# A change to a kernel

A Trainium2 kernel in raw Bass for eight cores. Each change is traced through the code before it is run; then its result is given, and at the end why.

## The inputs

From the reference program:

~~~python
D_MODEL = 1024
BATCH = 32
SEQ = 256
DEPTH = 2
DEC_BATCH = 2
DEC_SEQ = 2048
PAST_LEN = 512
GRID_W = 64
N_MIXERS = 2
N_HEADS = 16
HEAD_DIM = D_MODEL // N_HEADS
N_FOURIER_GROUPS = 4
FOURIER_GROUP = D_MODEL // N_FOURIER_GROUPS
WIN_ROWS_MAX = 8
WIN_COLS = 16
D_FF = -(-8 * D_MODEL // (3 * 256)) * 256
N_FOURIER_LAYERS = (DEPTH + N_MIXERS - 1) // N_MIXERS
N_NA_LAYERS = DEPTH // N_MIXERS
N_NORMS = 4
EPS = 1e-6
Q_BLOCK = 128
NEG_INF = -1e30
def setup_inputs(seed: int = 0) -> dict:
    key = jax.random.key(seed)
    ks = jax.random.split(key, 16)
    f32 = jnp.float32
    n = lambda k, shape, s: (jax.random.normal(k, shape, f32) * s)
    return {
        "x_prompt": n(ks[0], (BATCH, SEQ, D_MODEL), 1.0),
        "x_sample": n(ks[1], (DEC_BATCH, DEC_SEQ, D_MODEL), 1.0),
        "c": n(ks[2], (DEC_BATCH, D_MODEL), 1.0),
        "cache_k": n(ks[3], (DEC_BATCH, N_NA_LAYERS, PAST_LEN, N_HEADS, HEAD_DIM), 1.0),
        "cache_v": n(ks[4], (DEC_BATCH, N_NA_LAYERS, PAST_LEN, N_HEADS, HEAD_DIM), 1.0),
        "c_ctx": n(ks[5], (D_MODEL,), 1.0),
        "ada_w": n(ks[6], (DEPTH, D_MODEL, 6 * D_MODEL), 0.5 * D_MODEL ** -0.5),
        "ada_b": n(ks[7], (DEPTH, 6 * D_MODEL), 0.02),
        "norm_g": 1.0 + n(ks[8], (DEPTH, N_NORMS, D_MODEL), 0.01),
        "fourier_w_out": n(ks[9], (N_FOURIER_LAYERS, D_MODEL, D_MODEL), D_MODEL ** -0.5),
        "na_w_qkv": n(ks[10], (N_NA_LAYERS, D_MODEL, 3 * D_MODEL), D_MODEL ** -0.5),
        "na_rpb": n(ks[11], (N_NA_LAYERS, N_HEADS, 2 * WIN_ROWS_MAX - 1, 2 * WIN_COLS - 1), 0.1),
        "na_w_out": n(ks[12], (N_NA_LAYERS, D_MODEL, D_MODEL), D_MODEL ** -0.5),
        "ffn_w_gate": n(ks[13], (DEPTH, D_MODEL, D_FF), D_MODEL ** -0.5),
        "ffn_w_up": n(ks[14], (DEPTH, D_MODEL, D_FF), D_MODEL ** -0.5),
        "ffn_w_down": n(ks[15], (DEPTH, D_FF, D_MODEL), D_FF ** -0.5),
    }
~~~

## The kernel

This version passes the check below. Parts that the changes do not touch are left out, as marked.

~~~python
import numpy as np
import ml_dtypes
from contextlib import ExitStack
from itertools import chain
import concourse.bass as bass
import concourse.mybir as mybir
from concourse.bass_utils import run_bass_kernel_spmd
F32 = mybir.dt.float32
BF16 = mybir.dt.bfloat16
AF = mybir.ActivationFunctionType
ALU = mybir.AluOpType
D = 1024
# ... lines 13 to 27 left out
    def up(self, key, by=1):
        assert key not in self.seen, (self.name, key)
        self.seen.add(key)
        self.n += by
        self.at[key] = self.n
        return self.sem, by
    def of(self, key):
        if self.counting:
            return self.sem, self.at.get(key, 1)
        return self.sem, self.at[key]
# ... lines 38 to 51 left out
    def tile(self, name):
        return self.tiles[self.number(name)]
    def ended(self, name, sig, key):
        self.end[self.idx.get(name, 0)] = (sig, key)
# ... lines 56 to 64 left out
def emit(nc, T, counting):
# ... lines 66 to 95 left out
    with ExitStack() as st_:
        banks = [st_.enter_context(nc.psum_tensor("ps%d" % i, [128, 512], F32))[:, :] for i in range(8)]
# ... lines 98 to 106 left out
        def ring(name, tiles):
            r = T.setdefault(("ring", name), Ring(len(tiles)))
            r.begin(tiles)
            return r
        MM, SQ, HT, QT, KT, SG, MSB = (sig[n] for n in ("mm", "sq", "hT", "qT", "kT", "sg", "msb"))
        LNV, RSTD, EVA, EVD, PROD, TN, XUP = (sig[n] for n in ("lnv", "rstd", "evA", "evD", "prod", "tn", "xup"))
        BIAS, DVEC, CAS, BBF, FDC, DCF = (sig[n] for n in ("bias", "dvec", "ca", "bbf", "fdc", "dcfix"))
        PT, LNR, REC, OO, STG = (sig[n] for n in ("pT", "lnr", "rec", "oO", "stg"))
        XN, XSQ, XLN, XRS, XAB, XUV, XU, XSC = (sig[n] for n in ("xn", "xsq", "xln", "xrs", "xab", "xuv", "xu", "xsc"))
        CST, SCT, SGD, KTS = sig["cst"], sig["sct"], sig["sgd"], sig["kTs"]
        L_C, L_G, L_B, L_S, L_F, L_XO, L_XH, L_DX, L_BMC, OUT = (
            sig[n] for n in ("l_c", "l_g", "l_b", "l_s", "l_f", "l_xo", "l_xh", "l_dx", "l_bmc", "out"))
        L_XP = [sig["l_xp%d" % i] for i in range(8)]
        L_D = [sig["l_d%d" % i] for i in range(4)]
        ones = sb("ones", 0, (128,))
        dft256 = sb("dft256", 256, (3, 2, 256))
        bmc = sb("bmc", 256, (512,))
        cT = sb("cT", 3328, (8, 2), F32)
        scT = sb("scT", 3392, (8, 2))
        adaB = sb("adaB", 3424, (2, 48), F32)
        gT = sb("gT", 3808, (8, 8), F32)
        scal = sb("scal", 4064, (8,), F32)
        modT = sb("modT", 4096, (4, 48), F32)
        dv = sb("dv", 4864, (4, 32), F32)
        bbf = sb("bbf", 5376, (8,))
        fdc = sb("fdc", 5408, (8,), F32)
        xss = sb("xss", 5472, (24,), F32)
        xln = sb("xln", 5568, (24,), F32)
        xrs = sb("xrs", 5664, (24,), F32)
        xsc = sb("xsc", 5760, (4, 4), F32)
        ident = sb("ident", 5824, (128,))
        O_XP, O_XSO, O_XSH, O_W8, O_WD, O_RS = 6144, 38912, 55296, 64512, 80896, 92160
        O_TN, O_SG, O_SQ, O_A, O_B, O_SA, O_SB, O_ACT = 96256, 102400, 106496, 108544, 124928, 141312, 157696, 166912
        eps_v = scal[:, 2:3]
        Xp = sb("Xp", O_XP, (8, 1024), F32)
        Xso = sb("Xso", O_XSO, (8, 512), F32)
        Xsh = sb("Xsh", O_XSH, (8, 288), F32)
        msb_t = {("p", 0): sb("msb_p0", O_A, (8, 512), F32), ("p", 1): sb("msb_p1", O_B, (8, 512), F32),
                 ("s", 0): sb("msb_s0", O_SA, (8, 512), F32), ("s", 1): sb("msb_s1", O_SB, (8, 288), F32)}
        hT_t = {("p", 0): sb("hT_p0", O_A, (8, 512)), ("p", 1): sb("hT_p1", O_B, (8, 512)),
                ("s", 0): sb("hT_s0", O_SA, (8, 512)), ("s", 1): sb("hT_s1", O_SB, (8, 288))}
        act_t = {"p.0": sb("act_p0", O_ACT, (NFC, 1024)), "s.0": sb("act_s0", O_ACT, (NFC, 800)),
                 "p.1": sb("act_p1", O_ACT, (NFC, 1024)), "s.1": sb("act_s1", O_ACT, (NFC, 512))}
        w8 = ring("w8", [sb("w8_%d" % i, O_W8 + 4096 * i, (2, 8, 128)) for i in range(4)])
        wd = ring("wd", [sb("wd_%d" % i, O_WD + 5632 * i, (NFC, 128)) for i in range(2)])
        wx = ring("wx", [sb("wx%d" % i, O_SB + 4096 * i, (2, 8, 128)) for i in range(2)] +
                  [sb("wx%d" % (2 + i), O_XSH + 4096 * i, (2, 8, 128)) for i in range(2)])
        wdx = ring("wdx", [sb("wdx%d" % i, O_ACT + 22528 + 5632 * i, (NFC, 128)) for i in range(4)])
        rst = ring("rst", [sb("rst%d" % i, O_RS + 2048 * i, (512,), F32) for i in range(2)])
        tn = ring("tn", [sb("tn%d" % i, O_TN + 2048 * i, (512,), F32) for i in range(3)])
        sg = ring("sg", [sb("sg%d" % i, O_SG + 2048 * i, (512,), F32) for i in range(2)])
        sq = ring("sq", [sb("sq%d" % i, O_SQ + 1024 * i, (512,)) for i in range(2)])
        psum = ring("psum", banks[0:4])
# ... lines 160 to 165 stand in the diff
        fT_s = sb("fT_s", O_ACT, (8, 800))
        CA_s = sb("CA_s", O_ACT + 29184, (16, 256))
        U_lo = sb("U_lo", O_XSO, (12, 1024))
        U_hi = sb("U_hi", O_ACT + 8192, (4, 1024))
        stage_at = [O_SA, O_SA + 4096, O_SA + 8192, O_SA + 12288, O_A + 8192, O_A + 12288, O_B + 8192, O_B + 12288,
                    O_SB, O_SB + 4096, O_TN, O_RS, O_SA, O_SA + 4096, O_SA + 8192, O_SA + 12288]
        stage = [sb("stage%d" % i, o, (1024,), F32) for i, o in enumerate(stage_at)]
        fold = sb("fold", O_ACT + 40960, (1024,), F32)
        spare = sb("spare", O_TN + 4096, (1024,))
        dfts = [sb("dfts%d" % i, O_ACT + 16384 + 3200 * i, (4, 400)) for i in range(4)]
        dftx = sb("dftx", O_SG, (4, 400))
        qT_p = sb("qT_p", O_ACT, (8, 1024))
        V_p = sb("V_p", O_ACT + 16384, (8, 1024))
        kT_p = [sb("kT_p0", O_A + 8192, (8, 512)), sb("kT_p1", O_B + 8192, (8, 512))]
        pt_p = ring("pt_p", [sb("pT_p%d" % i, O_ACT + 32768 + 2048 * i, (2, 512)) for i in range(2)])
        stg = ring("stg", [sb("stg%d" % i, (O_ACT + 36864 + 2048 * i) if i < 4 else O_SG + 2048, (512,), F32) for i in range(5)])
        rec_p = ring("rec_p", [sb("rec_p%d" % i, O_SG + 1024 * i, (256,), F32) for i in range(2)])
        qT_s = sb("qT_s", O_XSH, (8, 512))
        kT_s = [sb("kT_s0", O_SA + 8192, (8, 512)), sb("kT_s1", O_SB + 4608, (8, 288))]
        V_s = sb("V_s", O_ACT + 30720, (7, 1024))
        bm = ring("bm", [sb("bm0", O_SA, (3, 512)), sb("bm1", O_SA + 3072, (3, 512)),
                         sb("bm2", O_SB, (3, 512)), sb("bm3", O_B + 12288, (3, 512))])
        ck = ring("ck", [sb("ck0", O_SA + 6144, (512,)), sb("ck1", O_SA + 7168, (512,))])
        cv = ring("cv", [sb("cv0", O_SB + 3072, (4, 128)), sb("cv1", O_XSH + 8192, (4, 128))])
        pt_s = ring("pt_s", [sb("pT_s%d" % i, O_A + 8192 + 2048 * i, (2, 512)) for i in range(4)] +
                    [sb("pT_s%d" % (4 + i), O_B + 8192 + 2048 * i, (2, 512)) for i in range(2)])
        pt_c = sb("pT_c", O_B + 15360, (2, 8, 32))
        rec_s = ring("rec_s", [sb("rec_s%d" % i, O_RS + 2048 * i, (512,), F32) for i in range(2)])
        COND = {"p": 0, "s": 1}
        LAYER = {"f": 0, "0": 0, "a": 1, "1": 1}
        WID = {"p": (512, 512), "s": (512, 288)}
        OFF = (0, 512)
        PREV = {"0": "f", "a": "0", "1": "a", "e": "1"}
        def blks_of(stg_):
            return (0,) if stg_ in ("s.1", "s.e") else (0, 1)
        def outs_of(stg_):
            return (0,) if stg_ in ("s.a", "s.1") else (0, 1)
        def before(stage_):
            return stage_[0] + "." + PREV[stage_[2]]
        def X(g, c, blk):
            if g == "p":
                return Xp[:, c, blk * 512:(blk + 1) * 512]
            return Xsh[:, c] if blk else Xso[:, c]
        def width(g, blk):
            return WID[g][blk]
        def cols(g, blk):
            return slice(OFF[blk], OFF[blk] + WID[g][blk])
        def dvv(l, cd, kind):
            return dv[:, l * 2 + cd, kind * 8:(kind + 1) * 8]
        def mod(l, cd, a, b):
            return modT[:, l * 2 + cd, a:b]
        def gate_vec(stage_):
            l = LAYER[stage_[2]]
            return dvv(l, COND[stage_[0]], 1 if stage_[2] in "fa" else 3)
        def pre_vecs(stage_):
            l, cd = LAYER[stage_[2]], COND[stage_[0]]
            if stage_[2] in "fa":
                return dvv(l, cd, 0), mod(l, cd, 0, 8)
            return dvv(l, cd, 2), mod(l, cd, 24, 32)
        def pre_ring(nxt, blk):
            if nxt == "p.f":
                return ot if blk else st
            return sc if nxt == "s.1" else st
        def post_ring(blk):
            return ot if blk else st
        def landed(r, pre, name):
            return sig["%s_%d" % (pre, r.number(name))].of(name)
        def mod_units(l, part):
            return [(l, part, j) for j in MODJ]
        def u_tile(P, kind, q):
            i = (P * 2 + kind) * 4 + q
            return U_lo[:, i] if i < 12 else U_hi[:, i - 12]
        def norm_steps(nxt, two):
            return 31 if two else 22
        def local_parts(u):
            if u == 4:
                return ((0, 0, 0, 0, 256), (0, 384, 256, 256, 512))
            if u == 5:
                return ((0, 128, 0, 0, 384), (1, 0, 384, -1, -1))
            return ((0, 256, 0, 128, 512), (1, 128, 384, 384, 512))
        def halo_cols(ap):
            return ap.rearrange("p (r c) -> p r c", c=32)[:, :, 24:32]
        def corner_cols(ap):
            return ap.rearrange("p (r c) -> p r c", c=32)[:, 12:16, 24:32]
        def up_ring(stg_, fc):
            return (wx, "wx") if stg_ == "s.1" and fc % 2 else (w8, "w8")
        def down_ring(stg_, dc):
            return (wdx, "wdx") if stg_ == "s.1" and 2 <= dc < 6 else (wd, "wd")
        def nothing(n):
            for _ in range(n):
                yield
        def sparse(gen, k):
            for _ in gen:
                for _ in range(k):
                    yield
        MODS1 = mod_units(1, 0) + mod_units(1, 1)
        QUARTERS = (("c", 0), ("c", 1), ("t", 0), ("c", 2), ("t", 1), ("c", 3), ("t", 2), ("t", 3))
        def at_groups(gen, where, count):
            def step():
                if count[0] in where:
                    next(gen, None)
                count[0] += 1
            return step
        ACT_FOLD = (16, 19, 22, 25, 28, 31, 40, 43, 46, 52, 54, 56)
        DVE_FOLD = (24, 28, 32, 36, 40, 44) + tuple(range(48, 58))
        def start_steps(ml0, np0):
            count = [0]
            def step():
                if count[0] % 2 == 0:
                    next(ml0, None)
                if count[0] >= 4:
                    next(np0, None)
                count[0] += 1
            return step
        def qkv_step(nb, at, vb, share):
            def step():
                next(nb, None)
                if vb:
                    for _ in range(share):
                        next(at, None)
            return step
        def key_step(at):
            count = [0]
            def step():
                for _ in range(2 - count[0] % 2):
                    next(at, None)
                count[0] += 1
            return step
        def pe_program(pe):
            def open_in(r, name):
                b = r.take(name)
                ev = r.before(name)
                if ev:
                    pe.wait_ge(*ev)
                return b
            def mods(units):
                for n0 in units:
                    n = ("mod",) + n0
                    wt = w8.take(n)
                    b = open_in(sc, n)
# ... lines 306 to 315 left out
            def post_stat(stg_, c, blk):
                x = (stg_, "post", blk)
                w = width(stg_[0], blk)
                b = open_in(post_ring(blk), x) if c == 0 else post_ring(blk).tile(x)
# ... lines 320 to 323 left out
            def pre_stat(stg_, c, blk):
                x = (stg_, "pre", blk)
                w = width(stg_[0], blk)
                r = pre_ring(stg_, blk)
                b = open_in(r, x) if c == 0 else r.tile(x)
# ... lines 329 to 345 left out
            def ffn_up(stg_, step):
# ... lines 347 to 349 left out
                def group(fc, wt, half, blk):
                    n = ("gu"[half], stg_, fc, blk)
                    b = open_in(psum, n)
# ... lines 353 to 379 left out
            def ffn_down(stg_, step):
# ... lines 381 to 383 left out
                for dc in range(8):
                    nd = ("dw", stg_, dc)
                    r, pre = down_ring(stg_, dc)
                    wt = r.take(nd)
                    for blk in blks:
                        n = ("m", stg_, dc, blk)
                        b = open_in(psum, n)
                        w = width(g, blk)
                        pe.wait_ge(*landed(r, pre, nd))
# ... lines 393 to 403 left out
            def project(stg_, src, waits, step):
                prior = None
                for jp in range(4):
                    n8 = ("pw", stg_, jp)
                    wt = w8.take(n8)
                    for a in range(2):
                        oc = 2 * jp + a
                        for blk in outs_of(stg_):
                            n = ("m", stg_, oc, blk)
                            b = open_in(psum, n)
# ... lines 414 to 431 left out
            def over_channels(q, step):
                for tc in range(8):
                    n = ("cd", q, tc)
                    b = open_in(psum, n)
# ... lines 436 to 443 left out
            def over_tokens(q, step):
                pe.wait_ge(*EVA.of(("cd", q, 6)))
                pe.wait_ge(*EVD.of(("cd", q, 7)))
                for lh in range(2):
                    for blk in range(2):
                        n = ("dft", "p", 2 * q + lh, blk)
                        b = open_in(psum, n)
# ... lines 451 to 458 left out
            def dft_s(step):
                pe.wait_ge(*L_DX.of("dftx"))
                for P in range(2):
                    for t in range(2):
# ... lines 463 to 467 left out
                        for dc in range(8):
                            n = ("dft", "s", P, t, dc)
                            b = open_in(psum, n)
# ... lines 471 to 476 left out
            def channel(step):
                n = ("fdc", "s")
                b = open_in(psum, n)
# ... lines 480 to 489 left out
                for blk in range(2):
                    w = width("s", blk)
                    for oc in range(8):
                        q, lh = oc // 2, oc % 2
                        n = ("ch", blk, oc)
                        b = open_in(psum, n)
# ... lines 496 to 508 left out
            def heads(stg_, jp, fresh, step):
# ... lines 510 to 512 left out
                for a in range(2):
                    oc = 2 * jp + a
                    for blk in ((0, 1) if oc >= 8 else outs_of(stg_)):
                        n = ("qk", stg_, oc, blk)
                        b = open_in(psum, n)
                        w = width(g, blk)
                        pe.wait_ge(*landed(w8, "w8", n8))
                        for ic in range(8):
                            if blk in fresh:
                                pe.wait_ge(*HT.of((stg_, blk, ic)))
                            m = pe.matmul(b[:, 0:w], lhsT=wt[:, a, ic], rhs=hT_t[g, blk][:, ic], start=ic == 0, stop=ic == 7)
                        fresh.discard(blk)
                        m.then_inc(*MM.up(n))
                        step()
                w8.ended(n8, MM, n)
            def values(stg_, vb, step):
                g = stg_[0]
                n8 = ("vw", stg_, vb)
                wt = w8.take(n8).rearrange("p a b c -> p (a b c)").rearrange("p (d n) -> p d n", d=8)
                for tc in range(8 if g == "p" else 7):
                    n = ("v", stg_, vb, tc)
                    b = open_in(psum, n)
                    blk, o = tc // 4, (tc % 4) * 128
                    rows = min(128, width(g, blk) - o)
                    pe.wait_ge(*landed(w8, "w8", n8))
                    for dc in range(8):
                        m = pe.matmul(b[0:rows, 0:256], lhsT=hT_t[g, blk][:, dc, o:o + rows], rhs=wt[:, dc],
                                      start=dc == 0, stop=dc == 7)
                    m.then_inc(*MM.up(n))
                    step()
                w8.ended(n8, MM, n)
            def attend_p():
                def scores(x):
                    _, seq, hp = x
                    blk, so = seq // 2, (seq % 2) * 256
                    pe.wait_ge(*KT.of(("p.a", hp, blk)))
                    pe.wait_ge(*QT.of(("p.a", hp, blk)))
                    b0 = open_in(sc, x + (0,))
                    b1 = open_in(sc, x + (1,))
                    for kc in range(2):
                        for h, b in ((0, b0), (1, b1)):
                            po = h * 64
                            m = pe.matmul(b[:, kc * 256:(kc + 1) * 256],
                                          lhsT=kT_p[blk][po:po + 64, hp, so + kc * 128:so + (kc + 1) * 128],
                                          rhs=qT_p[po:po + 64, hp, seq * 256:(seq + 1) * 256], start=True, stop=True)
# ... lines 558 to 564 stand in the diff
                    for h in range(2):
                        pe.wait_ge(*PT.of(x + (h,)))
                    for kc in range(2):
                        for h in range(2):
                            po = h * 64
                            pe.matmul(b[po:po + 64, 0:256], lhsT=V_p[:, seq * 2 + kc, hp * 128 + po:hp * 128 + po + 64],
                                      rhs=pT[:, h, kc * 256:(kc + 1) * 256], start=kc == 0, stop=False, skip_group_check=True)
                    for kc in range(2):
                        for h in range(2):
                            po = h * 64
                            m = pe.matmul(b[po:po + 64, 256:512], lhsT=ones[:, 0:64],
                                          rhs=pT[:, h, kc * 256:(kc + 1) * 256], start=False, stop=kc == 1,
# ... lines 577 to 582 stand in the diff
                        for hp in (2 * vb, 2 * vb + 1):
                            scores(("p", seq, hp))
                            if prior:
                                weigh(prior)
                            prior = ("p", seq, hp)
                            yield
                            yield
                            yield
                weigh(prior)
                yield
            def attend_s():
                pe.wait_ge(*CST.of("ident"))
                pe.wait_ge(*L_BMC.of("bmc"))
                pe.wait_ge(*KTS.of((7, 1)))
                pe.wait_ge(*QT.of(("s.a", 7, 0)))
                for h in range(2):
                    po = h * 64
                    b = open_in(sc, ("cor", h))
                    pe.matmul(b[0:32, 0:256], lhsT=ident[0:32, 0:32], rhs=bmc[0:32, h * 256:(h + 1) * 256], start=True, stop=False,
                              skip_group_check=True)
                    for hp in range(8):
                        m = pe.matmul(b[0:32, hp * 32:(hp + 1) * 32], lhsT=kT_s[1][po:po + 64, hp, 256:288],
                                      rhs=corner_cols(qT_s[po:po + 64, hp]), start=False, stop=hp == 7, skip_group_check=True)
                    m.then_inc(*MM.up(("cor", h)))
                yield
                def scores(hp, u):
                    x = ("s", hp, u)
                    b = [open_in(sc, x + (0,)), open_in(sc, x + (1,))]
                    if u == 0:
                        pe.wait_ge(*landed(ck, "ck", hp))
                    if u < 4:
                        for h in range(2):
                            po = h * 64
                            m = pe.matmul(b[h], lhsT=ck.tile(hp)[po:po + 64, u * 128:(u + 1) * 128], rhs=qT_s[po:po + 64, hp],
                                          start=True, stop=True)
                        m.then_inc(*MM.up(("sc",) + x))
                        if u == 3:
                            ck.ended(hp, MM, ("sc",) + x)
                        return
                    for h in range(2):
                        if u == 4:
                            pe.wait_ge(*landed(bm, "bm", (hp, h)))
                        pe.matmul(b[h], lhsT=ident, rhs=bm.tile((hp, h))[:, u - 4], start=True, stop=False, skip_group_check=True)
                    for kt, ko, c0, q0, q1 in local_parts(u):
                        for h in range(2):
# ... lines 628 to 637 left out
                def weigh(hp, u):
                    x = ("s", hp, u)
                    pT = pt_s.tile(x)
                    if u == 0:
                        o = open_in(ot, ("s", hp))
                        d = open_in(st, ("s", hp))
# ... lines 644 to 647 left out
                    else:
                        o, d = ot.tile(("s", hp)), st.tile(("s", hp))
# ... lines 650 to 751 left out
            def out_p(blk):
                yield OO.of(("p", 3, 7))
            project("p.a", lambda ic, blk: qT_p[:, ic, cols("p", blk)], out_p, lambda: None)
# ... lines 755 to 763 left out
            def out_s(blk):
                yield OO.of(("s", 7, 1))
# ... lines 766 to 777 left out
        def act_program(act):
            def rstd_of(x):
# ... lines 780 to 785 left out
                if x[1] == "post":
# ... lines 787 to 791 left out
                act.activation(out=t, in_=r.tile(x)[:, 0:w], func=AF.Ln, bias=eps_v, scale=1.0 / D).then_inc(*LNV.up(x))
                r.ended(x, LNV, x)
                act.wait_ge(*LNV.of(x))
                act.activation(out=t, in_=t, func=AF.Exp, scale=-0.5).then_inc(*RSTD.up(x))
            def norm(nxt):
# ... lines 797 to 801 left out
                for blk in bl:
                    rstd_of((prev, "post", blk))
# ... lines 804 to 809 left out
                def square(blk, c):
                    x = (nxt, "pre", blk)
                    act.wait_ge(*XUP.of((prev, blk, c)))
                    act.activation(out=hT_t[g, blk][:, c], in_=X(g, c, blk), func=AF.Square).then_inc(*SQ.up(x + (c,)))
                def shift(blk, c):
                    x = (nxt, "pre", blk, c)
# ... lines 816 to 819 left out
                for k in range(1, (31 if two else 22)):
# ... lines 821 to 824 left out
                    if k == 12:
                        rstd_of((nxt, "pre", 0))
                    if k == 21 and two:
                        rstd_of((nxt, "pre", 1))
# ... lines 829 to 833 left out
            def evac_m(stg_, oc, blk):
                n = ("m", stg_, oc, blk)
                x = (stg_, "post", blk, oc)
# ... lines 837 to 885 left out
            def first_norm():
                bvec = pre_vecs("p.f")[1]
                for c in range(8):
                    act.wait_ge(*L_XP[c].of(c))
                    for blk in range(2):
                        act.activation(out=hT_t["p", blk][:, c], in_=X("p", c, blk), func=AF.Square).then_inc(
                            *SQ.up(("p.f", "pre", blk, c)))
                for blk in range(2):
                    rstd_of(("p.f", "pre", blk))
                for c in range(8):
                    for blk in range(2):
                        x = ("p.f", "pre", blk, c)
# ... lines 898 to 901 left out
            def prep_s():
                for q in range(4):
# ... lines 904 to 912 left out
                    act.activation(out=xln[:, i:i + 4], in_=xss[:, i:i + 4], func=AF.Ln, bias=eps_v, scale=1.0 / D).then_inc(
# ... lines 914 to 956 left out
                            act.activation(out=fT_s[:, oc, cols("s", blk)], in_=psum.tile(n)[:, 0:width("s", blk)],
                                           func=AF.Copy).then_inc(*EVA.up(n))
                            if blk == 1:
                                psum.ended(n, EVA, n)
                        step()
            def heads(stg_, jp, step):
                g = stg_[0]
                for a in range(2):
                    oc = 2 * jp + a
                    for blk in ((0, 1) if oc >= 8 else outs_of(stg_)):
                        n = ("qk", stg_, oc, blk)
                        w = width(g, blk)
                        if oc < 8:
                            act.wait_ge(*MM.of(n))
                            q = qT_p[:, oc, cols(g, blk)] if g == "p" else qT_s[:, oc]
                            act.activation(out=q, in_=psum.tile(n)[:, 0:w], func=AF.Identity, scale=0.125).then_inc(
                                *QT.up((stg_, oc, blk)))
                            psum.ended(n, QT, (stg_, oc, blk))
                        elif g == "p":
                            act.wait_ge(*MM.of(n))
                            act.activation(out=kT_p[blk][:, oc - 8], in_=psum.tile(n), func=AF.Copy).then_inc(
                                *KT.up((stg_, oc - 8, blk)))
                        step()
            def values(stg_, vb, step):
                g = stg_[0]
                for tc in range(8 if g == "p" else 7):
                    n = ("v", stg_, vb, tc)
                    if g == "p" and tc % 2 == 0:
                        act.wait_ge(*MM.of(n))
                        act.activation(out=V_p[:, tc, 256 * vb:256 * vb + 256], in_=psum.tile(n)[:, 0:256],
                                       func=AF.Copy).then_inc(*EVA.up(n))
                    if g == "s" and tc < 5:
                        if vb == 0 and tc == 0:
                            for t2 in (3, 4, 5, 6, 7):
                                nv = ("v", "p.a", 3, t2)
                                act.wait_ge(*sig["so_%d" % stg.number(nv)].of(nv))
                        act.wait_ge(*MM.of(n))
                        act.activation(out=V_s[:, tc, 256 * vb:256 * vb + 256], in_=psum.tile(n)[:, 0:256],
                                       func=AF.Copy).then_inc(*EVA.up(n))
                        psum.ended(n, EVA, n)
                    step()
            def attend_p():
                def recip(x):
                    t = rec_p.take(x)
                    ev = rec_p.before(x)
# ... lines 1002 to 1008 stand in the diff
                for vb in range(4):
                    for seq in range(4):
                        for hp in (2 * vb, 2 * vb + 1):
                            x = ("p", seq, hp)
                            t = pt_p.take(x)
                            ev = pt_p.before(x)
                            if ev:
                                act.wait_ge(*ev)
                            act.wait_ge(*MM.of(("sc",) + x))
                            for h in range(2):
                                act.activation(out=t[:, h], in_=sc.tile(x + (h,)), func=AF.Exp).then_inc(*PT.up(x + (h,)))
                                sc.ended(x + (h,), PT, x + (h,))
                            yield
                            if prior:
                                recip(prior)
                            yield
                            yield
                            prior = x
                yield
                recip(prior)
            def attend_s():
                act.wait_ge(*XUP.of(("p.a", 1, 7)))
                for h in range(2):
                    act.wait_ge(*MM.of(("cor", h)))
                    act.activation(out=pt_c[0:32, h], in_=sc.tile(("cor", h))[0:32, 0:256].rearrange("p (a b) -> p a b", a=8),
                                   func=AF.Exp).then_inc(*PT.up(("cor", h)))
                    sc.ended(("cor", h), PT, ("cor", h))
                yield
                for hp in range(8):
                    for u in range(7):
                        x = ("s", hp, u)
                        t = pt_s.take(x)
                        ev = pt_s.before(x)
                        if ev:
                            act.wait_ge(*ev)
                        act.wait_ge(*MM.of(("sc",) + x))
                        for h in range(2):
                            act.activation(out=t[:, h], in_=sc.tile(x + (h,)), func=AF.Exp).then_inc(*PT.up(x + (h,)))
                            sc.ended(x + (h,), PT, x + (h,))
                        yield
                for _ in range(3):
                    yield
            act.wait_ge(*L_C.of("c"))
            act.activation(out=scT, in_=cT, func=AF.Silu).then_inc(*SCT.up("scT"))
            act.wait_ge(*L_S.of("scal"))
# ... lines 1054 to 1113 left out
            act.activation(out=xln[:, 0:1], in_=xss[:, 0:1], func=AF.Ln, bias=eps_v, scale=1.0 / D).then_inc(*XLN.up("table"))
# ... lines 1115 to 1117 left out
        def dve_program(dve):
# ... lines 1119 to 1147 left out
            def norm(nxt):
# ... lines 1149 to 1158 left out
                def tail(blk, c):
                    x = (prev, "post", blk)
# ... lines 1161 to 1176 left out
                def scale(blk, c):
                    x = (nxt, "pre", blk)
# ... lines 1179 to 1245 left out
            def first_norm(m00):
# ... lines 1247 to 1250 left out
                for c in range(8):
                    for blk in range(2):
                        x = ("p.f", "pre", blk)
# ... lines 1254 to 1264 left out
            def prep_s():
                for q in range(4):
# ... lines 1267 to 1274 left out
                    for k, src, term, plus in ((1, c, a, fold), (3, d, b, c)):
# ... lines 1276 to 1278 left out
                        elif q > 0:
# ... lines 1280 to 1359 left out
            def heads(stg_, jp, step):
                g = stg_[0]
                for a in range(2):
                    oc = 2 * jp + a
                    for blk in ((0, 1) if oc >= 8 else outs_of(stg_)):
                        n = ("qk", stg_, oc, blk)
                        if oc >= 8 and g == "p":
                            t = stg.take(n)
                            ev = stg.before(n)
                            if ev:
                                dve.wait_ge(*ev)
                            dve.wait_ge(*KT.of((stg_, oc - 8, blk)))
                            dve.tensor_copy(out=t, in_=psum.tile(n)).then_inc(*STG.up(n))
                            psum.ended(n, STG, n)
                        elif oc >= 8:
                            dve.wait_ge(*MM.of(n))
                            dve.tensor_copy(out=kT_s[blk][:, oc - 8], in_=psum.tile(n)[:, 0:width(g, blk)]).then_inc(
                                *KTS.up((oc - 8, blk)))
                            psum.ended(n, KTS, (oc - 8, blk))
                        step()
            def values(stg_, vb, step):
                g = stg_[0]
                for tc in range(8 if g == "p" else 7):
                    n = ("v", stg_, vb, tc)
                    if g == "p":
                        if tc % 2:
                            dve.wait_ge(*MM.of(n))
                            dve.tensor_copy(out=V_p[:, tc, 256 * vb:256 * vb + 256], in_=psum.tile(n)[:, 0:256]).then_inc(*EVD.up(n))
                        t = stg.take(n)
                        ev = stg.before(n)
                        if ev:
                            dve.wait_ge(*ev)
                        if tc % 2 == 0:
                            dve.wait_ge(*EVA.of(n))
                        dve.tensor_copy(out=t[:, 0:256], in_=psum.tile(n)[:, 0:256]).then_inc(*STG.up(n))
                        psum.ended(n, STG, n)
                    elif tc >= 5:
                        if vb == 0 and tc == 5:
                            for t2 in (3, 4, 5, 6, 7):
                                nv = ("v", "p.a", 3, t2)
                                dve.wait_ge(*sig["so_%d" % stg.number(nv)].of(nv))
                        rows = 32 if tc == 6 else 128
                        dve.wait_ge(*MM.of(n))
                        dve.tensor_copy(out=V_s[0:rows, tc, 256 * vb:256 * vb + 256], in_=psum.tile(n)[0:rows, 0:256]).then_inc(
                            *EVD.up(n))
                        psum.ended(n, EVD, n)
                    step()
            def attend_p():
# ... lines 1408 to 1416 stand in the diff
                    for seq in range(4):
                        for hp in (2 * vb, 2 * vb + 1):
                            yield
                            if prior:
                                finish(prior)
                            yield
                            yield
                            prior = ("p", seq, hp)
                yield
                finish(prior)
            def attend_s():
                yield
                def recip(hp, half):
                    n = ("s", hp, half)
                    if half == 0:
                        rec_s.take(("s", hp))
                        dve.wait_ge(*MM.of(("pv", "s", hp, 6)))
                    h = slice(256 * half, 256 * half + 256)
                    dve.reciprocal(out=rec_s.tile(("s", hp))[:, h], in_=st.tile(("s", hp))[:, h]).then_inc(*REC.up(n))
                def finish(hp):
                    for half in range(2):
                        n = ("s", hp, half)
                        h = slice(256 * half, 256 * half + 256)
                        dve.wait_ge(*REC.of(n))
                        dve.tensor_tensor(out=qT_s[:, hp, h], in0=ot.tile(("s", hp))[:, h], in1=rec_s.tile(("s", hp))[:, h],
                                          op=ALU.mult).then_inc(*OO.up(n))
                    ot.ended(("s", hp), OO, ("s", hp, 1))
                    st.ended(("s", hp), OO, ("s", hp, 1))
                for hp in range(8):
                    for u in range(7):
                        if hp > 0 and u in (0, 1):
                            recip(hp - 1, u)
                        if hp > 0 and u == 2:
                            finish(hp - 1)
                        yield
                for u in range(2):
                    recip(7, u)
                    yield
                finish(7)
                yield
            m00 = mods(mod_units(0, 0))
            first_norm(m00)
            ps = prep_s()
            step = at_groups(ps, DVE_FOLD, [0])
            for i, (kind, q) in enumerate(QUARTERS):
                if kind == "c":
# ... lines 1463 to 1539 left out
        def pool_program(pool):
# ... lines 1541 to 1562 left out
            def load_down(stg_, dc):
                name = ("dw", stg_, dc)
                r, pre = down_ring(stg_, dc)
# ... lines 1566 to 1568 left out
                pool.dma_start(out=r.tile(name), in_=dW[LAYER[stg_[2]] * 8 + dc].rearrange("p (a b) -> p a b", a=NFC)).then_inc(
                    *sig["%s_%d" % (pre, r.number(name))].up(name, 16))
# ... lines 1571 to 1575 left out
            def last_up(lo, hi):
                for fc in range(lo, hi):
# ... lines 1578 to 1580 left out
                    r, pre = up_ring("s.1", fc)
# ... lines 1582 to 1584 left out
                    pool.dma_start(out=r.tile(name), in_=guW[NFC + fc].rearrange("p (a b c) -> p a b c", a=2, b=8)).then_inc(
                        *sig["%s_%d" % (pre, r.number(name))].up(name, 16))
# ... lines 1587 to 1678 left out
                pass
            pool.wait_ge(*MM.of(("m", "p.1", 7, 1)))
            for dc in range(4):
                load_down("s.1", dc)
                for _ in last_up(14 + 2 * dc, 16 + 2 * dc):
                    pass
            for dc in range(4, 8):
                load_down("s.1", dc)
        def sp_program(sp):
            sp.dma_start(out=cT, in_=cT_in.rearrange("p (a b) -> p a b", a=8)).then_inc(*L_C.up("c", 16))
            sp.dma_start(out=scal, in_=scal_in).then_inc(*L_S.up("scal", 16))
            for c in range(8):
                sp.dma_start(out=Xp[:, c], in_=xT_in["p"][:, c * 1024:(c + 1) * 1024]).then_inc(*L_XP[c].up(c, 16))
                if c == 1:
                    sp.dma_start(out=adaB, in_=adaB_in.rearrange("p (a b) -> p a b", a=2)).then_inc(*L_B.up("adaB", 16))
                    sp.dma_start(out=gT, in_=gT_in.rearrange("p (a b) -> p a b", a=8)).then_inc(*L_G.up("gT", 16))
            for q in range(4):
                if q == 2:
                    sp.wait_ge(*HT.of(("p.f", 1, 7)))
                if q == 3:
                    sp.dma_start(out=dftx[0:1], in_=dftx_in.rearrange("p (a b) -> p a b", a=4)).then_inc(*L_DX.up("dftx", 16))
                    sp.wait_ge(*MM.of(("dft", "p", 7, 1)))
                    for i in range(2):
                        sp.dma_start(out=dfts[i], in_=dfts_in[i].rearrange("p (a b) -> p a b", a=4)).then_inc(*L_D[i].up(i, 16))
                    sp.wait_ge(*XU.of((0, 1, 1)))
                for k in range(4):
                    sp.dma_start(out=stage[4 * q + k], in_=xtok_in[:, (4 * q + k) * 1024:(4 * q + k + 1) * 1024]).then_inc(
                        *sig["stage_%d" % (4 * q + k)].up((q, k), 16))
            for i in range(2, 4):
                sp.dma_start(out=dfts[i], in_=dfts_in[i].rearrange("p (a b) -> p a b", a=4)).then_inc(*L_D[i].up(i, 16))
            sp.wait_ge(*MM.of(("dft", "s", 1, 1, 7)))
            sp.dma_start(out=Xso, in_=xT_in["so"].rearrange("p (a b) -> p a b", a=8)).then_inc(*L_XO.up("x", 16))
            sp.dma_start(out=Xsh, in_=xT_in["sh"].rearrange("p (a b) -> p a b", a=8)).then_inc(*L_XH.up("x", 16))
            for vb in range(4):
                for oc in (8 + 2 * vb, 9 + 2 * vb):
                    for blk in range(2):
                        n = ("qk", "p.a", oc, blk)
                        hp = oc - 8
                        sp.wait_ge(*STG.of(n))
                        sp.dma_start(out=kT_out[:, hp * 1024 + blk * 512:hp * 1024 + (blk + 1) * 512], in_=stg.tile(n)).then_inc(
                            *sig["so_%d" % stg.number(n)].up(n, 16))
                        stg.ended(n, sig["so_%d" % stg.number(n)], n)
                for tc in range(8):
                    n = ("v", "p.a", vb, tc)
                    sp.wait_ge(*STG.of(n))
# ... lines 1724 to 1729 stand in the diff
                sp.dma_start(out=yT_out["p"][:, c * 1024:(c + 1) * 1024], in_=Xp[:, c]).then_inc(*OUT.up(("p", c), 16))
            for c in range(8):
                sp.wait_ge(*XUP.of(("s.1", 0, c)))
                sp.dma_start(out=yT_out["s"][:, c * 512:(c + 1) * 512], in_=Xso[:, c]).then_inc(*OUT.up(("s", c), 16))
            sp.wait_ge(*OUT.of(("s", 7)))
            for tc in (3, 4, 5, 6, 7):
                n = ("v", "p.a", 3, tc)
                sp.wait_ge(*sig["so_%d" % stg.number(n)].of(n))
        with nc.Block() as block:
            @block.tensor
            def _(pe):
                pe_program(pe)
            @block.scalar
            def _(act):
                act_program(act)
            @block.vector
            def _(dve):
                dve_program(dve)
            @block.gpsimd
            def _(pool):
                pool_program(pool)
            @block.sync
            def _(sp):
                sp_program(sp)
def build_program():
    T = {}
    for _ in range(2):
        emit(bass.Bass("TRN2", target_bir_lowering=False), T, True)
    nc = bass.Bass("TRN2", target_bir_lowering=False)
    emit(nc, T, False)
    return nc
def _fm(a):
    t = a.shape[0]
    return np.ascontiguousarray(a.T.reshape(8, 128, t).transpose(1, 0, 2).reshape(128, 8 * t))
def _w8(w):
    n = w.shape[1]
    x = w.reshape(8, 128, n // 256, 2, 128)
    return np.ascontiguousarray(x.transpose(2, 1, 3, 0, 4).reshape(n // 256, 128, 2048))
def _consts():
    s = np.arange(256)
    ang = 2.0 * np.pi * ((s[:, None] * s[None, :]) % 256) / 256.0
    c256, s256 = np.cos(ang), np.sin(ang)
    def lay(m):
        return m.reshape(2, 128, 256).transpose(1, 0, 2)
    dft256 = np.stack([lay(c256), lay(s256), lay(-s256)], axis=1).reshape(128, 1536).astype(np.float32)
# ... lines 1775 to 1906 left out
~~~

## The check

Each version is built for the chip and then run in the instruction-level simulator with its race detector on. The run must end, and the outputs must be finite and agree with the reference within bounds. A version can fail by a data race, a semaphore race, a deadlock, NaN or inf, wrong values, a read of memory that it has not written, or a refusal by the build. The simulator fills memory that was never written with NaN and refuses most reads of bytes that still belong to an earlier tile.

## Change 1, to the kernel above

~~~diff
--- before.py
+++ after.py
@@ -160,6 +160,7 @@
         sc = ring("sc", banks[4:6])
         ot = ring("ot", banks[6:7])
         st = ring("st", banks[7:8])
+        otp = ring("otp", banks[6:8])
         AB_p = sb("AB_p", O_ACT, (4, 8, 512))
         AB_s = sb("AB_s", O_SA, (16, 800))
         fT_p = [sb("fT_p0", O_ACT + 32768, (8, 512)), sb("fT_p1", O_WD, (8, 512))]
@@ -558,7 +559,7 @@
                     m.then_inc(*MM.up(("sc",) + x))
                 def weigh(x):
                     _, seq, hp = x
-                    b = open_in(ot, x)
+                    b = open_in(otp, x)
                     pT = pt_p.tile(x)
                     pe.wait_ge(*EVA.of(("v", "p.a", hp // 2, seq * 2)))
                     pe.wait_ge(*EVD.of(("v", "p.a", hp // 2, seq * 2 + 1)))
@@ -577,6 +578,7 @@
                                           skip_group_check=True)
                     m.then_inc(*MM.up(("pv",) + x))
                     pt_p.ended(x, MM, ("pv",) + x)
+                pe.wait_ge(*LNV.of(("s.a", "pre", 1)))
                 prior = None
                 for vb in range(4):
                     for seq in range(4):
@@ -1002,7 +1004,7 @@
                     if ev:
                         act.wait_ge(*ev)
                     act.wait_ge(*MM.of(("pv",) + x))
-                    act.activation(out=t, in_=ot.tile(x)[:, 256:512], func=AF.Ln).then_inc(*LNR.up(x))
+                    act.activation(out=t, in_=otp.tile(x)[:, 256:512], func=AF.Ln).then_inc(*LNR.up(x))
                     act.wait_ge(*LNR.of(x))
                     act.activation(out=t, in_=t, func=AF.Exp, scale=-1.0).then_inc(*REC.up(x))
                 prior = None
@@ -1408,9 +1410,9 @@
                 def finish(x):
                     _, seq, hp = x
                     dve.wait_ge(*REC.of(x))
-                    dve.tensor_tensor(out=qT_p[:, hp, seq * 256:(seq + 1) * 256], in0=ot.tile(x)[:, 0:256], in1=rec_p.tile(x),
+                    dve.tensor_tensor(out=qT_p[:, hp, seq * 256:(seq + 1) * 256], in0=otp.tile(x)[:, 0:256], in1=rec_p.tile(x),
                                       op=ALU.mult).then_inc(*OO.up(x))
-                    ot.ended(x, OO, x)
+                    otp.ended(x, OO, x)
                     rec_p.ended(x, OO, x)
                 prior = None
                 for vb in range(4):
@@ -1724,6 +1726,7 @@
                     sp.dma_start(out=v_out[:, tc * 1024 + vb * 256:tc * 1024 + (vb + 1) * 256], in_=stg.tile(n)[:, 0:256]).then_inc(
                         *sig["so_%d" % stg.number(n)].up(n, 16))
                     stg.ended(n, sig["so_%d" % stg.number(n)], n)
+            sp.wait_ge(*MM.of(("u", "s.1", 19, 0)))
             for c in range(8):
                 for blk in range(2):
                     sp.wait_ge(*XUP.of(("p.1", blk, c)))
~~~

### Trace

1. The hunks in order:
 - A ring `otp` is added over `banks[6:8]`, the physical banks of `ot` (6) and `st` (7).
 - PE `weigh` opens its tile from `otp`.
 - PE `attend_p` gains `pe.wait_ge(*LNV.of(("s.a", "pre", 1)))` before its first scores.
 - ACT `recip` reads `otp.tile(x)[:, 256:512]`.
 - DVE `finish` reads `otp.tile(x)[:, 0:256]` and calls `otp.ended`.
 - SP waits for `MM ("u", "s.1", 19, 0)` before the y stores.

2. Slots of `otp`: there are 32 tiles, in the order vb, seq, hp. Tile 0, ("p",0,0), takes bank 6; tile 1, ("p",0,1), bank 7; tile 2, ("p",1,0), bank 6 after OO of tile 0; tile 16 takes bank 6; tile 31, ("p",3,7), bank 7. Each is 512 fp32, one bank. PE writes, ACT and DVE read; all are legal in PSUM. DVE takes one PSUM input and `rec_p` from SBUF. The numerator group starts columns 0:256, and the denominator uses `start=False` on cleared bits, as the Trainium skill's PSUM page allows for disjoint columns.

3. Does a new tile collide with an old user of bank 6 or 7? `otp` does not know the ends recorded in `ot` and `st`. `pre_ring("s.a", blk)` gives `st`, for both blocks, and `post_ring(1)` gives `ot`. On ACT, `norm` runs `rstd_of((prev, "post", blk))` before the pre ones, so a wait for LNV of ("s.a","pre",1) covers both banks. The added wait closes the old reads, provided that it can be met.

4. After attention: `project("p.a", ...)` takes `out_p`, whose event is `OO.of(("p", 3, 7))`, the last finish of the DVE loop. Post statistics on banks 6 and 7 consume the projection's outputs, so the handover back to `st` and `ot` is behind that event. No conflict follows here.

5. Can PE meet the new wait where it stands? `attend_p` is a generator, so the wait is emitted at its first `next`. `qkv_step` does `next(nb, None)` and then, only `if vb:`, `next(at, None)` `share` times. The calls that bind `nb` and `at` are left out. The names and printed waits fit `nb = norm("s.a")` under the p.a projections: `attend_s` on ACT later waits for `XUP ("p.a", 1, 7)`, so p.a precedes s.a.

6. Steps available before the first `next(at)`: SP drains per vb the key groups `8 + 2 * vb`, `9 + 2 * vb` and then eight values. One vb with its queries makes heads(vb) 2*2 = 4 steps, heads(4+vb) 4 steps, values 8 steps: 16. The generator yields 32*3 + 1 = 97 times, and each step of a later vb advances it `share` times. SP's order is support, not proof; query groups all placed before vb 0 would give 28 steps instead.

7. Steps that LNV needs: ACT `norm` has `for k in range(1, (31 if two else 22))` with `if k == 21 and two: rstd_of((nxt, "pre", 1))`. `blks_of("s.a")` is (0, 1), so `two` fits. With one iteration per `next`, the Ln that raises LNV ("s.a","pre",1) lies near the 21st step; vb 0 supplies 16.

8. Trip by hand at vb = 1. PE issues ("qk","p.a",2,0), then calls step 17: `next(nb)`, then `next(at)`, which emits the wait for LNV. PE's next group ("qk","p.a",2,1) is behind that wait on PE's stream. ACT evacuates ("qk","p.a",2,0) and runs its norm step 17; then it meets `act.wait_ge(*MM.of(n))` for ("qk","p.a",2,1). That matmul is never issued. ACT cannot reach `k == 21`, about four groups later, so LNV never rises. In addition any pre-statistics matmuls that PE's `norm` holds for steps 18 to 20 are behind the same wait.

9. Does ACT's own `attend_p` get around this? Its first step waits for `MM ("sc",...)`, which PE also issues only after the wait. It adds a second stop and no way out. The printed semaphores are monotone and no earlier increment can stand for LNV of that key.

10. SP's wait: D_FF is 2816, so NFC is 22 and fc 19 exists; `"gu"[half]` gives the name "u". It only delays stores of `Xp`; `w8`, `wx`, `wd` and `wdx` do not lie on `O_XP`. A consumer of OUT ("p", c) in the left-out lines is not visible. Nothing printed closes a cycle.

11. Weighing: bank reuse is ordered by the added wait, and the SP delay looks harmless. The likely fault is the place of that wait: PE waits in its own stream for an ACT instruction that needs later PE matmuls. It would hang on every schedule if vb 0 advances the norm by 16 steps; the unseen binding lines are the remaining doubt. The forecast is a deadlock.

Verdict before the run: it deadlocks (chance of passing: 27 in 100).

### Result

The version deadlocked.

~~~text
DeadlockException: Deadlock detected!
simulate(): machine quiescent with 5 timeline(s) still parked — deadlock:
  Core 0: ACT waits for PE, PE waits for ACT.
  Core 0: ACT is stuck at I-10806 (EventSemaphore, just before kernel.py:1021): s_mm (Sem100) is 475 and must be >= 476. PE I-4918 (Matmult, kernel.py:556) would add 1, but comes 8 instructions after I-4910, where PE is stuck; 508 more instructions would add to it.
  Core 0: PE is stuck at I-4910 (EventSemaphore, just after kernel.py:331): s_lnv (Sem109) is 17 and must be >= 18. ACT I-10850 (Activation, kernel.py:794) would add 1, but comes 44 instructions after I-10806, where ACT is stuck; 9 more instructions would add to it.
  Core 0: SP is stuck at I-14515 (EventSemaphore, just before kernel.py:1720): s_stg (Sem126) is 12 and must be >= 13. DVE I-13121 (TensorCopy, kernel.py:1374) would add 1, but comes 8 instructions after I-13113, where DVE is stuck; 35 more instructions would add to it.
  Core 0: DVE is stuck at I-13113 (EventSemaphore, just before kernel.py:1413): s_rec (Sem124) is 0 and must be >= 1. ACT I-10825 (Activation, kernel.py:1009) would add 1, but comes 19 instructions after I-10806, where ACT is stuck; 47 more instructions would add to it.
  Core 0: PL is stuck at I-14225 (EventSemaphore, just before kernel.py:1547): s_mm (Sem100) is 475 and must be >= 481. PE I-4918 (Matmult, kernel.py:556) would add 1, but comes 8 instructions after I-4910, where PE is stuck; 508 more instructions would add to it.
~~~

## Trying a fix

Steps 5 to 8 found this fault. PE I-4910 is the added wait: s_lnv is 17, needs 18, and ACT I-10850 raises it 44 instructions after I-10806. ACT stops there for s_mm 476, the first scores at PE I-4918, as step 9 adds. A repair can let PE emit first tiles unheld; `ot` and `st` from hp 2 supply that.

~~~diff
--- before.py
+++ after.py
@@ -161,5 +161,4 @@
         ot = ring("ot", banks[6:7])
         st = ring("st", banks[7:8])
-        otp = ring("otp", banks[6:8])
         AB_p = sb("AB_p", O_ACT, (4, 8, 512))
         AB_s = sb("AB_s", O_SA, (16, 800))
@@ -228,4 +227,6 @@
                 return ot if blk else st
             return sc if nxt == "s.1" else st
+        def pv_ring(x):
+            return st if x[2] >= 2 and x[2] % 2 else ot
         def post_ring(blk):
             return ot if blk else st
@@ -560,5 +561,5 @@
                 def weigh(x):
                     _, seq, hp = x
-                    b = open_in(otp, x)
+                    b = open_in(pv_ring(x), x)
                     pT = pt_p.tile(x)
                     pe.wait_ge(*EVA.of(("v", "p.a", hp // 2, seq * 2)))
@@ -579,5 +580,4 @@
                     m.then_inc(*MM.up(("pv",) + x))
                     pt_p.ended(x, MM, ("pv",) + x)
-                pe.wait_ge(*LNV.of(("s.a", "pre", 1)))
                 prior = None
                 for vb in range(4):
@@ -1005,5 +1005,5 @@
                         act.wait_ge(*ev)
                     act.wait_ge(*MM.of(("pv",) + x))
-                    act.activation(out=t, in_=otp.tile(x)[:, 256:512], func=AF.Ln).then_inc(*LNR.up(x))
+                    act.activation(out=t, in_=pv_ring(x).tile(x)[:, 256:512], func=AF.Ln).then_inc(*LNR.up(x))
                     act.wait_ge(*LNR.of(x))
                     act.activation(out=t, in_=t, func=AF.Exp, scale=-1.0).then_inc(*REC.up(x))
@@ -1411,7 +1411,7 @@
                     _, seq, hp = x
                     dve.wait_ge(*REC.of(x))
-                    dve.tensor_tensor(out=qT_p[:, hp, seq * 256:(seq + 1) * 256], in0=otp.tile(x)[:, 0:256], in1=rec_p.tile(x),
+                    dve.tensor_tensor(out=qT_p[:, hp, seq * 256:(seq + 1) * 256], in0=pv_ring(x).tile(x)[:, 0:256], in1=rec_p.tile(x),
                                       op=ALU.mult).then_inc(*OO.up(x))
-                    otp.ended(x, OO, x)
+                    pv_ring(x).ended(x, OO, x)
                     rec_p.ended(x, OO, x)
                 prior = None
~~~

The first eight tiles stay on `ot`, so the statistics on `st` can finish. Tile 9 first opens `st`; eight earlier tiles cost ACT over 56 instructions, more than the 44 up to LNV, so the ring's own wait should be met. Later users of banks 6 and 7 find the ends in their own rings. The risks are a left-out user of `st` during p attention and the delayed y stores, neither of which has run yet. A pass is likely. Chance of passing: 85 in 100.

The patched version passed the check.

The run confirms that the patched version, not run on a chip, finishes with right values and no race. The patch cures the fault: the statistics on `st` end before attention takes that bank. That their tiles come before tile 9 in PE's order rests on left-out lines; the run shows only that the ring's wait was met. It gives up the alternation for the first nine tiles; the odd-numbered ones from tile 9 on use bank 7. The forecast's step count leans on the left-out `share` and norm lines. SP's added wait passed too, but was never run alone.

## Why change 1 failed

A wait blocks every later instruction of its stream, so it may not precede work that the awaited engine needs first. The rule comes from the code and the message. The Trainium skill's page on hangs lists unsatisfiable semaphore waits, so a chip would hang too (not run). Before the change, p.a attention kept to `ot`, bank 6, and left bank 7 to the statistics in `st`; each ring's own `before` event ordered reuse.

The trace in hindsight. Steps 5 to 7 decided it, with step 8's point that PE's wait precedes work that ACT needs before its Ln.

Step 8 is false in "then it meets `act.wait_ge(*MM.of(n))` for ("qk","p.a",2,1)": ACT is parked at the scores wait, since `next(at)` follows `next(nb)` inside the same step. Step 9's "It adds a second stop" is therefore false; that wait is the first stop.

Steps 5 to 7 rested on left-out call sites for `nb`, `share` and the step order. The result fits them: PE is parked just after line 331, which lies in left-out lines and is likely a `pre_stat` matmul, and s_stg is 12, the 4 key groups and 8 values of vb 0. The exact step of the Ln stays unprinted. Step 10's SP wait also stands in the patched version, so it closes no cycle.

To carry over. When a wait is added at the head of a generator that is interleaved with another, find the step at which it is emitted and check that the awaited increment does not need instructions that the waiting engine issues later. If the wait protects one bank, place it just before that bank's first new use, and apply the same check there: where that use comes too early, it has to move too. The patch moves it for bank 7, from tile 1 to tile 9.
